# Transformer block: window attention, gated linear attention, and product-key expert layer

A Trainium2 kernel in Tile, and a series of changes to it. Each change is traced through the code, then its result is given.

The kernel streams weight blocks through `Stream`, which splits each into high and low parts so that TensorE can form fp32-like products in PSUM for the two attention branches, the merge and the expert queries. The expert layer then treats the first 160 tokens by row gathers (`gather`) and the other 352 densely over 128 blocks of `U` and `V`, three phases of `h_step` and `v_step`. Dense gates reach DRAM by two routes: one-hot matmuls fill `gd`, and 128 accumulating indirect DMAs (`scatter`) add the last 128 tokens' gates into the zeroed `g3`. The generators `route` and `gather` are stepped between the matmuls by `RS`, `feed` and `pump`, the last against running cost estimates. Tile's tracked dependencies order the buffers, and `after` adds the edges from one head's scatters to the next head and to the load of `g3`.

## The inputs

The reference program's inputs, by name, type and shape:

~~~text
x: float32 [1, 512, 1024]
norm_mix_g: float32 [1, 1024]
w_in: float32 [1, 1024, 6672]
w_gk2: float32 [1, 16, 512]
b_gk: float32 [1, 512]
gla_norm_g: float32 [1, 256]
q_norm_g: float32 [1, 64]
k_norm_g: float32 [1, 64]
attn_sinks: float32 [1, 16]
w_branch_a: float32 [1, 1024, 1024]
w_branch_b: float32 [1, 1024, 1024]
w_out: float32 [1, 1024, 1024]
norm_ffn_g: float32 [1, 1024]
w_peer_q: float32 [1, 1024, 2048]
peer_sub_keys: float32 [1, 8, 2, 128, 128]
peer_u: float32 [1, 16384, 1024]
peer_v: float32 [1, 16384, 1024]
~~~

## The kernel

This version passes the check below. Parts that the changes do not touch are left out, as marked.

~~~python
from contextlib import ExitStack
import numpy as np
import concourse.bass as bass
import concourse.tile as tile
from concourse import mybir
from concourse._compat import with_exitstack
F32 = mybir.dt.float32
F32R = mybir.dt.float32r
BF = mybir.dt.bfloat16
I32 = mybir.dt.int32
U32 = mybir.dt.uint32
AF = mybir.ActivationFunctionType
OP = mybir.AluOpType
AX = mybir.AxisListType
PSUM = bass.MemoryType.PSUM
DRAM = bass.MemoryType.DRAM
D = 1024
T = 512
NT = 4
KB = 8
EPS = 1e-6
NEG = -1e30
SM = dict(gmix=(0, 8), gffn=(8, 16), glag=(16, 18), bgk=(18, 22), qg=(22, 86), kg=(86, 150),
          sink=(150, 166), cos=(166, 198), sin=(198, 230))
NSM = 230
WB = (2, 3)
NGA = 5
NXU = 3
RS = (4, 7, 8, 10, 11, 11, 12, 13, 13, 14, 15, 15, 16, 17, 17, 18, 18, 19, 19, 20, 20, 21, 22, 22, 23, 23, 24, 24)
POOLLO = 8
DS = (1, 3, 5, 7, 9, 11, 13, 16)
LO = ((0, 2, 16, 0), (2, 2, 8, 32), (4, 4, 4, 48), (8, 8, 1, 64))
GH = [[f"gk{h}", f"gq{h}", f"gv{h}", f"gv{h}"] for h in range(4)]
UNITS = (["skv"] * 4 + ["glr"] + ["sq"] * 8 + ["gr"] * 8 + ["gb"] * 8
         + GH[0] + GH[1] + ["wb"] * WB[0] + GH[2] + ["wb"] * (WB[1] - WB[0]) + GH[3] + ["wb"] * (8 - WB[1])
         + ["ga"] * NGA + ["wa", "ga"] * (8 - NGA) + ["wa"] * NGA + ["wo"] * 8 + ["wpq"] * 16)
NB = 128
N0 = 76
NRING = 17
NHR = 9
NOO = 6
AHEAD = 5
LEAD = 25
TAIL = 5
SLACK = 3.0
DUTY = 0.92
NSB = 3
GL = 3
WA = 3
XG = 32
XR = 128 // XG
XS = -(-128 // XR)
XP_ = XG * XR
TG = 128 + XG
TB = 128 - XG
TD = T - TG
CT = 32
NCK = TD // CT
NSC = 128 // CT
NGR = (TD - 128) // 4
CQ = CT // 4
PHASES = [(0, N0)] + [(b, min(b + NRING + NHR, NB)) for b in range(N0, NB, NRING + NHR)]
DENSE = [(kind, b) for lo, hi in PHASES for kind in "UV" for b in range(lo, hi)]
@with_exitstack
def tile_block(ctx, tc, xT, wst, smalls, wgk2, keysT, uT, vv, u_rows, v_rows, out):
    nc = tc.nc
    ctx.enter_context(tc.manual_schedule())
    P = ctx.enter_context(tc.tile_pool(name="keep", bufs=1, side="left"))
    PS = ctx.enter_context(tc.tile_pool(name="psum", bufs=1, space=PSUM))
    sF = ctx.enter_context(ExitStack())
    F = sF.enter_context(tc.tile_pool(name="front", bufs=1, side="right"))
    xt = F.tile([128, KB, T], F32, name="xt", tag="gr")
    sm = P.tile([128, NSM], F32, name="sm")
    nc.sync.dma_start(sm, smalls)
    def S(n):
        return sm[:, SM[n][0]:SM[n][1]]
    ones = F.tile([128, 128], F32, name="ones")
    nc.vector.memset(ones, 1.0)
    eps = P.tile([128, 1], F32, name="eps")
    nc.vector.memset(eps, EPS)
    jp = F.tile([128, 128], I32, name="jp")
    nc.gpsimd.iota(jp, pattern=[[1, 128]], base=0, channel_multiplier=-1)
    ident = P.tile([128, 128], F32, name="ident")
    nc.vector.tensor_scalar(ident, jp, 0.0, None, op0=OP.is_equal)
    DR = ctx.enter_context(tc.tile_pool(name="scratch", bufs=1, space=DRAM))
    g3 = DR.tile([NB // 4 * 128 * 512, 1], F32, name="g3")
    zero = F.tile([128, 128], F32, name="zero")
    nc.gpsimd.memset(zero, 0.0)
    zq = [0]
    def zero_fill():
        if zq[0] < 16:
            nc.sync.dma_start(g3.rearrange("(n p a b) c -> n p a (b c)", n=16, p=128, b=128)[zq[0]],
                              zero[:, None, :].to_broadcast([128, 8, 128]))
            zq[0] += 1
    class Stream:
        def __init__(self, nraw, nsp, ahead):
            self.src, self.raw, self.hi, self.sp = [], {}, {}, {}
            self.nraw, self.nsp, self.ahead = nraw, nsp, ahead
            self.nd = self.nh = self.ns = 0
            self.lo_eng = lambda u: nc.gpsimd
            self.defer, self.goal, self.more = False, 0, 0
        def tile(self, tag, dt, u, n):
            k = u - len(UNITS)
            if k >= 0 and k % (n + 1) == n:
                return Dn.tile([128, 1024], dt, name=f"{tag}{u}", tag=tag + "x", bufs=1)
            return P.tile([128, 1024], dt, name=f"{tag}{u}", tag=tag, bufs=n)
        def dmas(self, n):
            while self.nd < min(n, len(self.src)):
                r = self.tile("raw", F32, self.nd, self.nraw)
# ... lines 110 to 112 left out
        def his(self, n):
            while self.nh < min(n, len(self.src)):
                u = self.nh
                self.dmas(u + 1)
                hi = self.tile("whi", F32R, u, self.nsp)
# ... lines 118 to 120 left out
        def splits(self, n):
            while self.ns < min(n, len(self.src)):
                u = self.ns
                self.his(u + 1)
                r, hi = self.raw.pop(u), self.hi.pop(u)
                lo = P.tile([128, 1024], F32R, name=f"wlo{u}", tag="wlo", bufs=self.nsp)
                self.lo_eng(u).tensor_tensor(lo, r, hi.bitcast(F32), OP.subtract)
                self.sp[u] = (hi, lo)
                self.ns += 1
        def get(self, u):
# ... lines 131 to 135 left out
            self.dmas(u + self.nraw + self.more + 1)
            return self.sp.pop(u)
    st = Stream(3, 3, 2)
    for i in range(len(UNITS)):
# ... lines 140 to 148 left out
    def unit(name):
        assert UNITS[pos[0]] == name, (UNITS[pos[0]], name, pos[0])
        pos[0] += 1
        return st.get(pos[0] - 1)
    mi, nm = [0], [4]
    def mbank(shape=None, dt=F32):
        mi[0] += 1
        return PS.tile(shape or [128, 512], dt, name=f"mm{mi[0]}", tag=f"M{mi[0] % nm[0]}")
    ones_acc = {}
    def split(hi_ap, lo_ap, src, lo_eng=None, hi_eng=None):
        (hi_eng or nc.scalar.copy)(hi_ap, src)
        (lo_eng or nc.gpsimd).tensor_tensor(lo_ap, src, hi_ap.bitcast(F32), OP.subtract)
    def proj(w, act, n=T, c0=0, bank=None, each=None):
        whi, wlo = w
        ahi, alo = act
        ps = bank if bank is not None else mbank()
        whi = whi.rearrange("p (k c) -> p k c", k=KB)
        wlo = wlo.rearrange("p (k c) -> p k c", k=KB)
        for kb in range(KB):
            for i, (a, b) in enumerate(((whi, ahi), (whi, alo), (wlo, ahi))):
                nc.tensor.matmul(ps[:, :n], a[:, kb, :], b[:, kb, c0:c0 + n],
                                 start=(kb == 0 and i == 0), stop=(kb == KB - 1 and i == 2))
            if each is not None:
                each()
        return ps
# ... lines 174 to 186 left out
    def tables(n):
        nc.scalar.preload_act_table_set(n)
    def newton(r, src, sc, m):
        nc.vector.tensor_scalar(m, src, sc, EPS, OP.mult, OP.add)
        nc.vector.tensor_tensor(m, m, r, OP.mult)
        nc.vector.tensor_tensor(m, m, r, OP.mult)
        nc.vector.tensor_scalar(m, m, -0.5, 1.5, OP.mult, OP.add)
        nc.vector.tensor_tensor(r, r, m, OP.mult)
    LNEXP = "natural_log_exp_and_others"
    hhi = P.tile([128, KB, T], F32R, name="hhi", tag="hhi")
    hlo = P.tile([128, KB, T], F32R, name="hlo", tag="hlo")
    sW = ctx.enter_context(ExitStack())
    W = sW.enter_context(tc.tile_pool(name="swa", bufs=1, side="left"))
    Bt = F.tile([128, 4, T], F32, name="Bt", tag="Bt")
    tables(LNEXP)
    st.lo_eng = lambda u: nc.vector if u < 2 else nc.gpsimd
    for kb in range(KB):
        g = S("gmix")[:, kb:kb + 1]
# ... lines 205 to 209 left out
    rb = F.tile([128, T], F32, name="rb", tag="rb")
    rt = F.tile([128, 2, NT], F32, name="rt")
    def x_norm():
        for kb in range(KB):
            s = W.tile([128, T], F32, name="xsq", tag="t2", bufs=6)
# ... lines 215 to 222 left out
        ssq = PS.tile([128, 512], F32, name="ssq", tag="O")
        sst = PS.tile([128, 512], F32, name="sst", tag="PT")
# ... lines 225 to 232 left out
    H = (hhi, hlo)
    mcur = W.tile([128, 128], U32, name="mcur")
    nc.vector.tensor_scalar(mcur, jp, 0.0, None, op0=OP.is_le)
    mprev = W.tile([128, 128], U32, name="mprev")
    nc.vector.tensor_scalar(mprev, jp, 0.0, None, op0=OP.is_gt)
    fcur = W.tile([128, 128], F32, name="fcur")
    nc.vector.tensor_scalar(fcur, jp, 0.0, None, op0=OP.is_ge)
    fprev = W.tile([128, 128], F32, name="fprev")
    nc.vector.tensor_scalar(fprev, jp, 0.0, None, op0=OP.is_lt)
    mbd = F.tile([128, 128], U32, name="mbd")
    nc.vector.tensor_scalar(mbd, jp, 0.0, None, op0=OP.is_ge)
    nc.vector.memset(mbd[0:64, 64:128], 0)
    qg8 = W.tile([128, 64], F32, name="qg8")
    nc.vector.tensor_scalar(qg8, S("qg"), 0.125, None, op0=OP.mult)
    kgq = W.tile([128, 64], F32, name="kgq")
    nc.vector.tensor_copy(kgq[:, 0:16], S("kg")[:, 0:16])
    nc.vector.tensor_tensor(kgq[:, 16:], S("kg")[:, 16:], qg8[:, 16:], OP.mult)
    nsink = W.tile([128, 16], F32, name="nsink")
# ... lines 251 to 253 left out
    qrot = W.tile([128, 4, NT, 8], F32, name="qrot")
# ... lines 255 to 257 left out
    sq = F.tile([128, NT, 1024], F32, name="sqraw", tag="gb")
    sk = W.tile([128, NT, 256], F32, name="skraw")
    sv = W.tile([128, NT, 256], F32, name="sv")
    qT = F.tile([128, KB, T], F32, name="qT", tag="A16")
    kT = W.tile([128, 2, T], F32, name="kT")
    def heads_norm(raw, nt, t, g):
        nh = 8 // nt
        s = W.tile([128, T], F32, name="hsq", tag="t2", bufs=6)
# ... lines 266 to 268 left out
        ss = W.tile([128, 8], F32, name="hss", tag="hss", bufs=4)
        nc.vector.tensor_reduce(ss, s.rearrange("p (h d) -> p h d", d=64), AX.X, OP.add)
        s1 = W.tile([128, 2, 8], F32, name="hsr", tag="hsr", bufs=4)
# ... lines 272 to 278 left out
    def rotate(r4, tabs, nt, nh):
        x1, x2 = r4[:, :, :, 0:8], r4[:, :, :, 8:16]
        tm = [W.tile([128, NT, 8, 8], F32, name=f"rp{i}", tag="rp", bufs=4)[:, 0:nt, 0:nh] for i in range(4)]
# ... lines 282 to 285 left out
    def transpose_to(dst, srcs, tag):
        p = PS.tile([128, 512], F32, name="tp", tag=tag)
        for i, s in enumerate(srcs):
            nc.tensor.transpose(p[:, i * 128:(i + 1) * 128], s, ident)
        nc.scalar.copy(dst, p[:, :len(srcs) * 128].rearrange("p (a b) -> p a b", b=128))
    def q_prep(c):
        def tr(t):
            transpose_to(qT[:, 4 * c:4 * c + 4, t * 128:(t + 1) * 128],
                         [sq[:, t, (4 * c + i) * 128:(4 * c + i + 1) * 128] for i in range(4)], "PT" if t % 2 else "O")
        raw = sq[:, :, c * 512:(c + 1) * 512]
        r4 = raw.rearrange("p t (h d) -> p t h d", d=64)
        ss = W.tile([128, NT, 8], F32, name="qss", tag="qss", bufs=3)
        rr = W.tile([128, NT * 8], F32, name="qsr", tag="qss", bufs=3)
        m_ = W.tile([128, NT * 8], F32, name="qsm", tag="qss", bufs=3)
        for t in range(NT):
            s = W.tile([128, T], F32, name="hsq", tag="t2", bufs=6)
# ... lines 302 to 321 left out
        def tr(t):
            transpose_to(kT[:, :, t * 128:(t + 1) * 128],
                         [sk[:, t, i * 128:(i + 1) * 128] for i in range(2)], "PT" if t % 2 else "O")
# ... lines 325 to 334 left out
    obh = F.tile([128, KB, T], F32R, name="obh", tag="obh")
    obl = F.tile([128, KB, T], F32R, name="obl", tag="obl")
    def fillers():
        while fill:
            fill.pop(0)()
        st.splits(st.goal)
        st.dmas(st.goal + st.nraw - st.ahead)
    def swa():
        st_ = {}
        def a(i):
            t, kvb, hf = i // 4, (i // 2) % 2, i % 2
            sp = PS.tile([128, 2, 2, 256], F32, name="sp", tag="S2")
# ... lines 347 to 356 left out
            m = W.tile([128, 4, 128], F32, name="sm_", tag="t2", bufs=6)
# ... lines 358 to 366 left out
            stt = W.tile([128, 5, 4], F32, name="stt", tag="stt", bufs=4)
# ... lines 368 to 371 left out
            p = W.tile([128, 4, 128], F32, name="p_", tag="t2", bufs=6)
# ... lines 373 to 376 left out
            nc.vector.reciprocal(den, den)
            nc.gpsimd.tensor_tensor(p, p, den[:, :, None].to_broadcast([128, 4, 128]), OP.mult)
            st_[i] = p
        def b(i):
            t = i // 4
            p = st_[i]
            pt = PS.tile([128, 4, 128], F32, name="pt", tag="PT")
            for j in range(4):
                nc.tensor.transpose(pt[:, j], p[:, j], ident)
            pc = W.tile([128, 4, 128], F32, name="pc", tag="pc", bufs=2)
            nc.vector.tensor_tensor(pc, pt, fcur[:, None, :].to_broadcast([128, 4, 128]), OP.mult)
            pp = None
            if t:
                pp = W.tile([128, 4, 128], F32, name="pp", tag="pp", bufs=2)
                nc.vector.tensor_tensor(pp, pt, fprev[:, None, :].to_broadcast([128, 4, 128]), OP.mult)
            st_[i] = (pc, pp)
        def c(i):
            t, kvb, hf = i // 4, (i // 2) % 2, i % 2
            pc, pp = st_.pop(i)
            o = PS.tile([128, 2, 128], F32, name="o_", tag="M3" if i % 2 else "O")
            for q, pr in enumerate((pc, pp)[:1 + min(t, 1)]):
# ... lines 398 to 402 left out
        def d(i, o):
            t, kvb, hf = i // 4, (i // 2) % 2, i % 2
            bs = slice(kvb * 4 + hf * 2, kvb * 4 + hf * 2 + 2)
            ts = slice(t * 128, t * 128 + 128)
            split(obh[:, bs, ts], obl[:, bs, ts], o, lo_eng=nc.vector)
# ... lines 408 to 423 left out
    def step(n=1):
        for _ in range(n):
            while side:
                try:
                    next(side[0])
                    break
                except StopIteration:
                    side.pop(0)
    def flush():
        while side:
            step()
    wait = [0]
    def tick():
        wait[0] -= 1
        while wait[0] <= 0 and side:
            try:
                wait[0] += next(side[0]) or 4
            except StopIteration:
                side.pop(0)
        wait[0] = max(wait[0], 0)
    side.append(x_norm())
    def evac(dst, src, t, dve=None):
        if t % 2 if dve is None else dve:
            nc.vector.tensor_scalar(dst, src, rt[:, 0, t:t + 1], None, op0=OP.mult)
        else:
            nc.scalar.activation(dst, src, AF.Copy, scale=rt[:, 0, t:t + 1])
# ... lines 450 to 459 left out
    glr = W.tile([16, T], F32, name="glr")
    nc.scalar.copy(glr, ps[0:16, :])
    nc.vector.tensor_tensor(glr, glr, rb[0:16, :], OP.mult)
    wg2 = W.tile([16, T], F32, name="wg2")
    nc.sync.dma_start(wg2, wgk2)
    zm = W.tile([128, T], F32, name="zm")
    nc.gpsimd.memset(zm, 1.0)
    nc.gpsimd.memset(zm.rearrange("p (c s) -> p c s", s=64)[:, :, 0:1], 0.0)
    def decay():
        for h in range(4):
            z = PS.tile([128, T], F32, name="z", tag="PT" if h % 2 else "O")
            nc.tensor.matmul(z, wg2[:, h * 128:(h + 1) * 128], glr, start=True, stop=True)
            az = W.tile([128, T], F32, name="az", tag="t2", bufs=6)
# ... lines 473 to 475 left out
            mz = W.tile([128, T], F32, name="mz", tag="t2", bufs=6)
# ... lines 477 to 489 left out
    gr = F.tile([128, KB, T], F32, name="gr", tag="gr")
    NR = 3
    late, fill = [], []
    def gr_act(d):
        fill.append(lambda: nc.scalar.activation(gb[:, d], gr[:, d], AF.Tanh, scale=0.5))
        late.append(d)
    def gr_late():
        while fill:
            fill.pop(0)()
        while late:
            d = late.pop(0)
            nc.vector.scalar_tensor_tensor(gr[:, d], gb[:, d], 1.0, gr[:, d], OP.add, OP.mult)
    for d in range(8):
        w = unit("gr")
        if d == NR:
            flush()
            gb = F.tile([128, KB, T], F32, name="gb", tag="gb")
# ... lines 507 to 513 left out
            gr_act(d)
            if d < 2 * NR:
                gr_act(d - NR)
    for d in range(8):
        w = unit("gb")
        zero_fill()
        zero_fill()
        ps = proj(w, H, each=tick)
        gr_late()
        nc.vector.tensor_tensor(gb[:, d], ps, rb, OP.mult)
        (fill.append if st.defer else lambda f: f())(lambda d=d: nc.scalar.activation(gb[:, d], gb[:, d], AF.Tanh, scale=0.5))
    flush()
    nm[0] = 4
    while fill:
        fill.pop(0)()
    sW.close()
    sG = ctx.enter_context(ExitStack())
    G = sG.enter_context(tc.tile_pool(name="gla", bufs=1, side="right"))
    oT = F.tile([128, 8, T], F32, name="oT", tag="A16")
    am = []
    for i in range(2):
        a_ = G.tile([128, NT, 128], F32, name=f"am{i}")
        nc.gpsimd.memset(a_, 0.0)
        am.append(a_)
    qk, vh = {}, {}
    def rr_step(n=1):
        for _ in range(n):
            if side:
                g = side.pop(0)
                try:
                    next(g)
                    side.append(g)
                except StopIteration:
# ... lines 547 to 549 left out
        def f():
            n[0] += 1
            if n[0] == 4:
                rr_step(1)
        return f
    def gla_units(h):
        for n in ("gk", "gq"):
            w = unit(f"{n}{h}")
            ps = proj(w, H)
            t_ = G.tile([128, T], F32, name=f"{n}{h}", tag=n, bufs=2)
# ... lines 560 to 563 left out
        v = G.tile([128, NT, 256], F32, name=f"v{h}", tag="v", bufs=2)
# ... lines 565 to 572 left out
    SC = 128 ** -0.5
    def gla(h):
        B = Bt[:, h]
# ... lines 576 to 578 left out
        qt = G.tile([128, T], F32, name="qt", tag="qt", bufs=1)
        kt = G.tile([128, T], F32, name="kt", tag="kt", bufs=1)
        tmp = lambda: G.tile([128, T], F32, name="gt", tag="gt", bufs=3)
# ... lines 582 to 587 left out
        nc.scalar.activation(e2, d1, AF.Exp, scale=-1.0 / 16)
        nc.gpsimd.tensor_tensor(kt, k, e2, OP.mult)
        d4 = tmp()
        nc.vector.tensor_tensor(c8(d4), B8[:, :, 63:64].to_broadcast([128, 8, 64]), B8, OP.subtract)
        e3 = tmp()
        nc.scalar.activation(e3, B, AF.Exp, scale=1.0 / 16)
        dd = G.tile([128, 8], F32, name="dd", tag="dd", bufs=2)
# ... lines 595 to 597 left out
        nc.scalar.activation(e4, d4, AF.Exp, scale=1.0 / 16)
        nc.gpsimd.tensor_tensor(k, k, e4, OP.mult)
        dt = G.tile([128, NT], F32, name="dt", tag="dt", bufs=2)
        d2 = dd.rearrange("p (t c) -> p t c", c=2)
        nc.vector.tensor_tensor(dt, d2[:, :, 0], d2[:, :, 1], OP.mult)
        yield
        a = PS.tile([128, 2, NT, 128], F32, name="att", tag="S2")
# ... lines 605 to 610 left out
        A = am[h % 2]
# ... lines 612 to 618 left out
        kp = PS.tile([128, 3, 128], F32, name="kp", tag="PT")
        for t in range(3):
            nc.tensor.transpose(kp[:, t], k[:, t * 128:t * 128 + 128], ident)
        ke = G.tile([128, 3, 128], F32, name="ke", tag="ke", bufs=1)
        nc.scalar.copy(ke, kp)
        yield
        s = PS.tile([128, 4, 256], F32, name="st", tag="S2")
# ... lines 626 to 628 left out
        for t in range(3):
            n = G.tile([128, 256], F32, name="state", tag="state", bufs=3)
# ... lines 631 to 636 left out
        for eb in range(2):
            es = slice(eb * 128, eb * 128 + 128)
            o = PS.tile([128, T], F32, name="og", tag="PT" if eb else "O")
# ... lines 640 to 647 left out
        for eb in range(2):
            s_ = G.tile([128, T], F32, name="gsq", tag="gt", bufs=3)
# ... lines 650 to 653 left out
        ss = PS.tile([128, T], F32, name="gss", tag="PT" if h % 2 else "O")
        nc.tensor.matmul(ss, ones, sqs[0], start=True, stop=True)
        tables(LNEXP)
        r = G.tile([128, T], F32, name="grr", tag="gr_", bufs=1)
        nc.scalar.activation(r, ss, AF.Ln, bias=eps, scale=1.0 / 256)
        nc.scalar.activation(r, r, AF.Exp, scale=-0.5)
        newton(r, ss, 1.0 / 256, G.tile([128, T], F32, name="gl", tag="gt", bufs=3))
# ... lines 661 to 664 left out
    def wb_units(ds):
        for d in ds:
            w = unit("wb")
            ps = proj(w, (obh, obl), each=mid())
            nc.vector.scalar_tensor_tensor(gb[:, d], gb[:, d], 1.0, ps, OP.add, OP.mult)
            yield
# ... lines 671 to 689 left out
    gat = F.tile([128, 4, T], F32, name="gat", tag="Bt")
    def ga_unit(d):
        w = unit("ga")
        ps = proj(w, H, each=mid())
        gas[d] = gat[:, d] if d < 4 else gr[:, d - 4]
        nc.vector.tensor_tensor(gas[d], ps, rb, OP.mult)
    def ga_act(d):
        nc.scalar.activation(gas[d], gas[d], AF.Tanh, scale=0.5)
    oah = F.tile([128, KB, T], F32R, name="oah", tag="obh")
    oal = F.tile([128, KB, T], F32R, name="oal", tag="obl")
    def oa_split(d):
        nc.vector.scalar_tensor_tensor(oT[:, d], gr[:, d], 0.5, oT[:, d], OP.mult, OP.mult)
        split(oah[:, d], oal[:, d], oT[:, d], lo_eng=(nc.vector if d % 2 else nc.gpsimd))
    for d in range(NGA):
        ga_unit(d)
# ... lines 705 to 713 left out
    sG.close()
    sM = ctx.enter_context(ExitStack())
    M = sM.enter_context(tc.tile_pool(name="merge", bufs=1, side="right"))
    mh = P.tile([128, KB, T], F32R, name="mh", tag="hhi")
    ml = P.tile([128, KB, T], F32R, name="ml", tag="hlo")
    mrs = {}
    def wa_unit(d):
        w = unit("wa")
        ps = proj(w, (oah, oal))
        r = M.tile([128, T], F32, name="mr", tag="mr", bufs=8)
        nc.vector.scalar_tensor_tensor(r, gas.pop(d), 1.0, ps, OP.add, OP.mult)
        nc.vector.tensor_tensor(r, r, gb[:, d], OP.add)
        mrs[d] = r
    for d in range(8):
# ... lines 728 to 731 left out
        if d == 6:
            for e in range(7):
                split(mh[:, e], ml[:, e], mrs[e], lo_eng=(nc.vector if e % 2 else nc.gpsimd))
    split(mh[:, 7], ml[:, 7], mrs[7], lo_eng=nc.vector)
    x2 = F.tile([128, KB, T], F32, name="xt2", tag="gr")
    nc.sync.dma_start(x2, xT)
    sM.close()
    bt4 = F.tile([128, 4, T], F32, name="bt4", tag="Bt")
    x1 = F.tile([128, KB, T], F32, name="x1T", tag="A16")
    XP = ctx.enter_context(tc.tile_pool(name="xtok", bufs=1, side="left"))
    ssq = PS.tile([128, 512], F32, name="ssq2", tag="S2")
    xtok = XP.tile([128, D], F32, name="xtok")
    xtk2 = XP.tile([128, D], F32, name="xtk2")
    x1s = DR.tile([128, NT, D], F32, name="x1s")
    x1t = F.tile([128, NT, D], F32, name="x1t", tag="gb")
    sR = ctx.enter_context(ExitStack())
    RA = sR.enter_context(tc.tile_pool(name="work", bufs=1, side="left"))
    def slot(dt=F32, name="oo", n=1024):
        return RA.tile([128, n], dt, name=name, tag="oo", bufs=NOO)
# ... lines 751 to 754 left out
    xuh = F.tile([128, KB, T], F32R, name="xuh", tag="obh")
    xul = F.tile([128, KB, T], F32R, name="xul", tag="obl")
    def x1_tail(d):
        if d >= 6:
            nc.tensor.matmul(ssq, ones, sqs.pop(d), start=(d == 6), stop=(d == 7))
        p = PS.tile([128, NT, 128], F32, name="tp", tag="PT" if d % 2 else "O")
        for t in range(NT):
            nc.tensor.transpose(p[:, t], x1[:, d, t * 128:(t + 1) * 128], ident)
        return p
    for d in range(9):
        if d < 8:
# ... lines 766 to 773 left out
            if 0 < d < 7:
                nc.vector.tensor_tensor(s, s, sqs.pop(d - 1), OP.add)
            sqs[d] = s
        if d:
# ... lines 778 to 780 left out
    xh = P.tile([128, KB, T], F32R, name="xh", tag="hhi")
    xl = P.tile([128, KB, T], F32R, name="xl", tag="hlo")
    tables(LNEXP)
    rb = F.tile([128, T], F32, name="rb2", tag="rb")
# ... lines 785 to 789 left out
    xn0 = F.tile([128, KB, 256], F32, name="xn0", tag="gr")
    XN, XU = (xh, xl), (xuh, xul)
    misc = XP.tile([128, 512], F32, name="misc")
    qpt = [xtk2[:, 0:T], xtk2[:, T:], misc[:, 0:T]]
    hr, qps = {}, {}
    def xn_hi(kb):
        h = bt4[:, kb % 4]
        nc.vector.scalar_tensor_tensor(h, x1[:, kb], S("gffn")[:, kb:kb + 1], rb, OP.mult, OP.mult)
        nc.scalar.copy(xh[:, kb], h)
        hr[kb] = h
    def xn_lo(kb):
        eng = nc.vector if kb in (1, 3, 6) else nc.gpsimd
        eng.tensor_tensor(xl[:, kb], hr[kb], xh[:, kb].bitcast(F32), OP.subtract)
        h = hr.pop(kb)
        nc.scalar.copy(xn0[:, kb, 0:128], h[:, 0:128])
        nc.scalar.copy(xn0[:, kb, 128:128 + XP_].rearrange("p (r t) -> p r t", t=XG),
                       h[:, None, 128:TG].to_broadcast([128, XR, XG]))
    def xtok_fill(dst, c, n, hf):
        p = PS.tile([128, 512], F32, name="tp", tag="PT" if hf else "O")
        for i in range(4):
            nc.tensor.transpose(p[0:n, i * 128:(i + 1) * 128], xn0[:, hf * 4 + i, c:c + n], ident)
        nc.scalar.copy(dst[0:n, hf * 512:(hf + 1) * 512], p[0:n, :])
    def row_tile(name):
        return R.tile([128, D], F32, name=name, tag="er", bufs=4)
# ... lines 814 to 830 left out
    def scores(hp):
        qp = qps.pop(hp)
        sc = PS.tile([128, NT, 128], F32, name="sc", tag="PT" if hp % 2 else "O")
        for t in range(NT):
# ... lines 835 to 837 left out
        if hp % 2:
            h = hp // 2
            cd = cdt[h % 2]
            for a0, na, nb, o in ((0, 2, 16, 0), (2, 2, 8, 32), (4, 4, 4, 48), (8, 8, 1, 64)):
                (nc.vector if h == 7 else nc.gpsimd).tensor_tensor(
                    cd[:, :, o:o + na * nb].rearrange("p t (a b) -> p t a b", b=nb),
                    va[:, :, hh - 1, a0:a0 + na, None].to_broadcast([128, NT, na, nb]),
                    va[:, :, hh, None, 0:nb].to_broadcast([128, NT, na, nb]), OP.add)
    def cands(h):
        top16([(best[:, t, h], posu[:, t, h], cdt[h % 2][:, t], c2t[t]) for t in range(NT)])
    for hp in range(17):
# ... lines 849 to 867 left out
        if hp == NXU - 1:
# ... lines 869 to 871 left out
            Dn = ctx.enter_context(tc.tile_pool(name="dense", bufs=1, side="right"))
            R = sR.enter_context(tc.tile_pool(name="route", bufs=1, side="left"))
            gate = R.tile([128, NT, 8, 16], F32, name="gate")
            best = gate
            idf = R.tile([128, NT, 2, 16, 8], BF, name="idf")
            idd = R.tile([128, NT, 16, 8], BF, name="idd")
            iof = R.tile([128, 128], F32, name="iof")
            nc.gpsimd.iota(iof, pattern=[[1, 128]], base=0, channel_multiplier=0, allow_small_or_imprecise_dtypes=True)
            qb = Dn.tile([128, 4096], F32, name="qb", tag="gbuf", bufs=2)
            qpt = [qb[:, i * T:(i + 1) * T] for i in range(2)]
        if hp == 9:
            c16 = R.tile([128, 16, 8], BF, name="c16")
            clo = R.tile([128, 16, 8], BF, name="clo")
            for c_, steps in ((c16, ((0, 16, 1, 0),)), (clo, LO)):
                for a0, na, st_, b0 in steps:
                    nc.gpsimd.iota(c_[:, a0:a0 + na], pattern=[[st_, na], [0, 8]], base=b0, channel_multiplier=0,
                                   allow_small_or_imprecise_dtypes=True)
    cands(7)
    gd = DR.tile([NB // 4, 128, NCK - NSC, 4 * CT], F32, name="gd")
    hs = DR.tile([N0 - NRING, 128, TD], F32, name="hs")
# ... lines 892 to 900 left out
    pb = R.tile([128, 2, NT, 128], BF, name="pb")
    pbf = pb.rearrange("p s t x -> p s (t x)")
    def kh(v):
        return v.rearrange("p (t k h) -> p t k h", t=NT, h=8)
# ... lines 905 to 916 left out
    def eq_mult(t, sd):
        eq = R.tile([128, 16, 128], BF, name="eq", tag="eq", bufs=1)
# ... lines 919 to 926 left out
    def decode(t):
        ij = R.tile([128, 2, 128], F32, name="ij", tag="ij", bufs=2)
        for sd in range(2):
            eq = eq_mult(t, sd)
            yield
            yield from tree(ij[:, sd], eq)
        gf = gate[:, t].rearrange("p h k -> p k h")
        if t == 0:
            nc.vector.scalar_tensor_tensor(eidx, ij[:, 0], 128.0, ij[:, 1], OP.mult, OP.add)
            nc.vector.tensor_copy(wgt.rearrange("p (k h) -> p k h", h=8), gf)
            return
        if t == 3:
            nc.vector.tensor_copy(w3.rearrange("p (k h) -> p k h", h=8), gf)
            place(ij)
            return
        gk = R.tile([128, 128], F32, name="gkh", tag="gkh")
        nc.vector.tensor_copy(gk.rearrange("p (k h) -> p k h", h=8), gf)
        if t == 1:
            e1 = R.tile([128, 128], I32, name="e1")
            nc.vector.scalar_tensor_tensor(e1, ij[:, 0], 128.0, ij[:, 1], OP.mult, OP.add)
            for r in range(XR):
                rs, n = slice(r * XG, (r + 1) * XG), min(XS, 128 - r * XS)
                nc.sync.dma_start(eid2[rs, 0:n], e1[0:XG, r * XS:r * XS + n])
                nc.sync.dma_start(wgt2[rs, 0:n], gk[0:XG, r * XS:r * XS + n])
        yield
        p = PS.tile([128, 3, 128], F32, name="ijp", tag="PT")
        for i, s_ in enumerate((ij[:, 0], ij[:, 1], gk)):
            nc.tensor.transpose(p[:, i], s_, ident)
        ijg = R.tile([128, 3, 128], F32, name="ijg", tag="ijg", bufs=2)
        nc.scalar.copy(ijg, p)
        ijgs[t] = ijg
    addr = XP.tile([128, 128], I32, name="addr")
    w3 = XP.tile([128, 128], F32, name="w3")
    gap = XP.tile([1, 1], F32, name="gap")
    scs, heads = [], [[] for _ in range(8)]
    def place(ij):
        r4 = R.tile([128, 128], I32, name="r4")
        tk = R.tile([128, 4], I32, name="tk")
        nc.gpsimd.iota(tk[:, 0:1], pattern=[[0, 1]], base=0, channel_multiplier=1)
        nc.vector.tensor_scalar(tk[:, 1:2], tk[:, 0:1], 96, None, OP.bitwise_and)
        tf = R.tile([128, 4], F32, name="tf")
        nc.vector.tensor_copy(tf[:, 0:2], tk[:, 0:2])
        nc.vector.scalar_tensor_tensor(tf[:, 2:3], tf[:, 1:2], 3.0, tf[:, 0:1], OP.mult, OP.add)
        nc.vector.tensor_copy(r4, ij[:, 0])
        nc.vector.tensor_scalar(r4, r4, 3, None, OP.bitwise_and)
        a = ij[:, 1]
        nc.vector.scalar_tensor_tensor(a, ij[:, 0], 32.0, a, OP.mult, OP.add)
        nc.vector.tensor_scalar(a, a, 512.0, tf[:, 2:3], OP.mult, OP.add)
        f = R.tile([128, 128], F32, name="pf")
        nc.vector.tensor_copy(f, r4)
        nc.vector.scalar_tensor_tensor(addr, f, 32.0 - 16384.0, a, OP.mult, OP.add)
    def scatter(h, k):
        c = k * 8 + h
        nc.gpsimd.memset(gap, 0.0)
        i = nc.gpsimd.indirect_dma_start(
            out=g3, out_offset=bass.IndirectOffsetOnAxis(ap=addr[:, c:c + 1], axis=0), in_=w3[:, c:c + 1],
            in_offset=None, compute_op=OP.add).ins
        tc.declare_no_dep(i, group=f"head{h}", reason="a token's experts differ within a head")
        tc.add_to_no_dep_group(f"head{h}", i)
        heads[h].append(i)
        if h and k == 0:
            after(i, h - 1)
        pool[0] += 1.13
    def after(i, h):
        for o in heads[h]:
            tc.add_manual_dep(i, o.name, mybir.DependencyInfo(mybir.DependencyClass.Sync, mybir.DependencyReason.DATA),
                              reason="the same place can be another head's")
    ijgs, hot, gbs = {}, {}, {}
    pe, dve, dma, pool = [0.0], [0.0], [0.0], [0.0]
    gout = []
    def xfer(us):
        dma[0] += us / DUTY
    def onehot(n):
        t, t0 = divmod(TG + 4 * n, 128)
        ijg = ijgs[t]
        o = slot(F32, "oh").rearrange("p (s k x) -> p s k x", s=2, k=4)
        nc.vector.tensor_tensor(o[:, 0], iof[:, None, :].to_broadcast([128, 4, 128]),
                                ijg[:, 1, t0:t0 + 4][:, :, None].to_broadcast([128, 4, 128]), OP.is_equal)
        for k in range(4):
            nc.vector.tensor_scalar(o[:, 1, k], iof, ijg[:, 0, t0 + k:t0 + k + 1], ijg[:, 2, t0 + k:t0 + k + 1],
                                    OP.is_equal, OP.mult)
        hot[n] = o
    def gmm(n):
        c, q = divmod(n, CQ)
        if gout:
            gout.pop(0)()
        if q == 0:
            gbs[c] = Dn.tile([128, 128, CT], F32, name="gbuild", tag="gbuf", bufs=2)
        o = hot.pop(n)
        p = PS.tile([128, 4, 128], F32, name="gp", tag=("M2", "M3", "O")[n % 3])
        for k in range(4):
            nc.tensor.matmul(p[:, k], o[:, 0, k], o[:, 1, k], start=True, stop=True)
        nc.scalar.copy(gbs[c].rearrange("p i t -> p t i")[:, q * 4:q * 4 + 4, :], p)
        if q == CQ - 1:
            g = gbs.pop(c).rearrange("p (q i) t -> p q (i t)", i=4)
            def put(x):
                nc.sync.dma_start(gd[x:x + 4, :, c].rearrange("q j x -> j q x"), g[:, x:x + 4])
                xfer(0.9)
            gout.extend([lambda x=x: put(x) for x in range(0, 32, 4)])
    def route():
# ... lines 1027 to 1033 left out
        mx = R.tile([128, 32], F32, name="gmax")
# ... lines 1035 to 1038 left out
        pos_ = positions()
        next(pos_)
        dve[0] += 4.5
        yield
        next(pos_, None)
        dve[0] += 3.5
        yield
        d1 = decode(1)
        for c in (2.4, 0.9, 0.5, 2.7, 0.9, 0.5):
            next(d1)
            dve[0] += c
            yield
        ss = R.tile([128, 32], F32, name="gsum")
        nc.vector.tensor_reduce(ss, b32, AX.X, OP.add)
        nc.vector.reciprocal(ss, ss)
        nc.vector.tensor_tensor(b32, b32, ss[:, :, None].to_broadcast([128, 32, 16]), OP.mult)
        next(d1)
        dve[0] += 2.8
        yield
        d3 = decode(3)
        for c in (2.4, 0.9, 0.5, 2.7, 0.9, 0.5):
            next(d3)
            dve[0] += c
            yield
        next(d3, None)
        dve[0] += 2.8
        scs.extend((h, k) for h in range(8) for k in range(16))
        yield
        d0 = decode(0)
        for c in (2.4, 0.9, 0.5, 2.7, 0.9, 0.5):
            next(d0)
            dve[0] += c
            yield
        next(d0, None)
        dve[0] += 0.5
        next(d1, None)
        for i in range(AHEAD):
            onehot(i)
            dve[0] += 1.62
            yield
        dec = None
        for i in range(NGR):
            t = (TG + 4 * i) // 128 + 1
            k = i - (128 * (t - 1) - TG) // 4 if t > 2 else i
            if t < NT - 1 and k in DS:
                if k == DS[0]:
                    dec = decode(t)
                next(dec, None)
                dve[0] += 1.15
            if i + AHEAD < NGR:
                onehot(i + AHEAD)
                dve[0] += 1.62
            gmm(i)
            pe[0] += 0.896
            yield
        while gout:
            gout.pop(0)()
    late, early, acc2 = [False], [0], []
    sel = XP.tile([128, XG], F32, name="sel")
    nc.gpsimd.tensor_tensor(sel, ident[:, 0:XG], ident[:, XG:2 * XG], OP.add)
    for r in range(2, XR):
        nc.gpsimd.tensor_tensor(sel, sel, ident[:, r * XG:(r + 1) * XG], OP.add)
    nc.gpsimd.memset(misc[:, 384:384 + 2 * XS], 0.0)
    def gather():
        steps = ([("u", s_) for s_ in range(128)] + [("x", s_) for s_ in range(XS)]
                 + [("v", s_) for s_ in range(128)] + [("y", s_) for s_ in range(XS)])
        rows, grp, gk, n = {}, None, 4, 0
        act = {"u": (hd, wgt, xtok, eidx), "x": (hd2, wgt2, xtk2, eid2)}
        for k, (kind, s_) in enumerate(steps):
            while n < min(len(steps), k + (5 if late[0] else 4)):
                for _ in range(4 if late[0] else 1):
                    if n == len(steps):
                        break
                    if late[0]:
                        if gk == 4:
                            grp, gk = Dn.tile([128, 4, D], F32, name="rows", tag="gbuf", bufs=2), 0
                        rows[n] = grp[:, gk]
                        gk += 1
                    else:
                        rows[n] = row_tile("row")
                        early[0] = n + 1
                    kn, sn = steps[n]
                    m = 128 if kn in "uv" else XP_
                    nc.gpsimd.indirect_dma_start(
                        out=rows[n][0:m, :], out_offset=None, in_=u_rows if kn in "ux" else v_rows,
                        in_offset=bass.IndirectOffsetOnAxis(ap=(eidx if kn in "uv" else eid2)[0:m, sn:sn + 1], axis=0))
                    n += 1
                    pool[0] += 1.13
            m = 128 if kind in "uv" else XP_
            cur = rows.pop(k)[0:m, :]
            if kind in act:
                h_, _, x_, _ = act[kind]
                nc.vector.scalar_tensor_tensor(cur, cur, 1.0, x_[0:m, :], OP.mult, OP.mult,
                                               accum_out=h_[0:m, s_:s_ + 1])
            else:
                h_, w_ = (hd, wgt) if kind == "v" else (hd2, wgt2)
                if s_ == 0:
                    nc.scalar.activation(h_[0:m, :], h_[0:m, :], AF.Gelu)
                    nc.vector.tensor_tensor(w_[0:m, :], w_[0:m, :], h_[0:m, :], OP.mult)
                    acc = Lt.tile([128, D], F32, name="acc" + kind)
                    if kind == "v":
                        nc.sync.dma_start(acc, x1s[:, 0])
                if kind == "y" and s_ == 0:
                    nc.vector.tensor_scalar(acc[0:m, :], cur, w_[0:m, 0:1], None, op0=OP.mult)
                else:
                    nc.vector.scalar_tensor_tensor(acc[0:m, :], cur, w_[0:m, s_:s_ + 1], acc[0:m, :], OP.mult, OP.add)
                if kind == "v" and s_ == 127:
                    nc.sync.dma_start(out[0:128, :], acc)
            dve[0] += 1.31 if kind in "vy" else 1.2
            xfer(1.27)
            if k + 1 == early[0]:
                early[0] = 0
            yield
        acc2.append(acc)
    ring, gts, wrs, ws, accs = {}, {}, {}, {}, {}
    later = []
    def get(kind, b):
        assert DENSE[pos[0] - base] == (kind, b)
        pos[0] += 1
        xfer(1.27)
        return st.get(pos[0] - 1)
    def spilled(b):
        return NRING <= b < N0
    def h_step(b, each=None):
        w = get("U", b)
        bank = PS.tile([128, 512], F32, name="hp", tag=f"M{b % 2}")
        ps = proj(w, XN, n=TD, c0=TG, bank=bank, each=each)
        if spilled(b):
            g = Dn.tile([128, TD], F32, name="hw", tag="hw", bufs=3)
        elif b < N0 or (b - N0) % (NRING + NHR) < NRING:
            g = ring[b] = Dn.tile([128, TD], F32, name="ring", tag="ring", bufs=NRING)
        else:
            g = ring[b] = Lt.tile([128, TD], F32, name="hr", tag="hr", bufs=NHR)
# ... lines 1172 to 1176 left out
        for f in later[:2]:
            f()
        del later[:2]
    def h_load(b):
        if spilled(b):
            ring[b] = Lt.tile([128, TD], F32, name="hr", tag="hr", bufs=NHR)
            nc.sync.dma_start(ring[b], hs[b - NRING])
            xfer(0.5)
    def g_load(q):
        g = Lt.tile([128, NCK, 4 * CT], F32, name="gt", tag="gt", bufs=2)
        nc.sync.dma_start(g[:, 0:NCK - NSC], gd[q])
        i = nc.sync.dma_start(g[:, NCK - NSC:], g3.rearrange("(q p x) c -> q p (x c)", p=128, x=512)[q]).ins
        if q == 0:
            assert not scs
            after(i, 7)
        xfer(1.8)
        gts[q] = g
    def w_a(b):
# ... lines 1195 to 1197 left out
        wr = Lt.tile([128, TD], F32, name="wr", tag="wr", bufs=3)
        nc.vector.tensor_tensor(wr.rearrange("p (c t) -> p c t", t=CT),
                                ring.pop(b).rearrange("p (c t) -> p c t", t=CT), g, OP.mult)
        dve[0] += (2 * TD + 200) / 960
        hi = Lt.tile([128, TD], F32R, name="wh", tag="wh", bufs=5)
        nc.scalar.copy(hi, wr)
        wrs[b] = (wr, hi)
    def w_b(b):
        wr, hi = wrs.pop(b)
        lo = Lt.tile([128, TD], F32R, name="wl", tag="wl", bufs=4)
        nc.vector.tensor_tensor(lo, wr, hi.bitcast(F32), OP.subtract)
        ws[b] = (hi, lo)
# ... lines 1210 to 1215 left out
    def v_step(b, first, last):
        w = get("V", b)
        for c in range(8) if first else range(7, -1, -1):
            v_mm(c, b, w, first, last)
        ws.pop(b)
        pe[0] += 24 * (TD / 2400 + 0.014)
    base = len(UNITS)
    def lo_eng(u):
        if u - base < POOLLO:
            return nc.gpsimd
        dve[0] += 1.142
        return nc.vector
    st.lo_eng, st.more = lo_eng, 1
# ... lines 1229 to 1231 left out
    def feed():
        due[0] += per
        while due[0] >= 1:
            due[0] -= 1
            next(r_, None)
    def pump():
        for x in (dve, dma, pool):
            x[0] = max(x[0], pe[0] - SLACK)
        while side and max(dve[0], dma[0], pool[0]) < pe[0] + SLACK:
            step()
    def sum_phase(ph):
        def add(c, src):
            nc.vector.tensor_tensor(yT[:, c], yT[:, c], src, OP.add)
            dve[0] += 0.47
        for c in (7, 6):
            if ph:
                t = Lt.tile([128, TD], F32, name="ev", tag="wr", bufs=3)
                nc.scalar.copy(t, accs[c][:, 0:TD])
                later.append(lambda c=c, t=t: add(c, t))
            else:
                nc.scalar.copy(yT[:, c], accs[c][:, 0:TD])
        for c in range(5, -1, -1):
            a = accs[c][:, 0:TD]
            later.append(lambda c=c, a=a: add(c, a) if ph else nc.scalar.copy(yT[:, c], a))
    def finish(c):
        z = yT[:, c]
        nc.vector.tensor_tensor(z, z, accs[c][:, 0:TD], OP.add)
        def tr():
            p = PS.tile([128, 4, 128], F32, name="yt", tag=BANKS[c])
# ... lines 1261 to 1273 left out
    BANKS = ("S2", "S2", "PT", "O", "M2", "M3", "M0", "M1")
    for ph, (b0, b1) in enumerate(PHASES):
        for b in range(b0, b1):
# ... lines 1277 to 1281 left out
            h_step(b, feed if LEAD <= b < N0 - TAIL else None)
            if b == RS[0]:
                dve[0] = 27.0
            for _ in range(RS.count(b)):
                next(r_)
            if b == RS[-1]:
                side.append(gather())
            if b == N0 - TAIL - 1:
# ... lines 1290 to 1295 left out
                Lt = ctx.enter_context(tc.tile_pool(name="late", bufs=1, side="right"))
                yT = Lt.tile([128, 8, TD], F32, name="yT")
            if b == N0 - GL:
                g_load(0)
                g_load(1)
            for x in scs[:NSB]:
                scatter(*x)
            del scs[:NSB]
            if b >= RS[-1]:
                pump()
        while later:
            later.pop(0)()
        big = PS.tile([128, 2, 512], F32, name="oacc", tag="S2")
        for c, tg in enumerate(BANKS):
            accs[c] = big[:, c] if c < 2 else PS.tile([128, 512], F32, name="oa", tag=tg)
# ... lines 1311 to 1314 left out
        for b in range(b0, b1 - 2 if end else b1):
# ... lines 1316 to 1324 left out
            if b == NB - 6:
                flush()
                xr = Dn.tile([128, 4, D], F32, name="xr", tag="gbuf", bufs=2)
# ... lines 1328 to 1334 left out
    for c in range(7, -1, -1):
# ... lines 1336 to 1338 left out
        if len(trs) > 2:
            trs.pop(0)()
        if c == 3:
            for hf in range(2):
                ch = slice(hf * 512, (hf + 1) * 512)
                ps = PS.tile([128, 512], F32, name="xo", tag=f"M{1 - hf}")
# ... lines 1345 to 1349 left out
def layout(inputs):
    f = np.float32
    A = {k: np.asarray(v) for k, v in inputs.items()}
# ... lines 1353 to 1362 left out
    def ws(w):
        n = w.shape[1] // 128
        return w.reshape(8, 128, n, 128).transpose(2, 1, 0, 3).reshape(n, 128, 1024)
    def tm(w, kk):
        n = w.shape[1]
        return w.reshape(8 // kk, kk, 128, n).transpose(0, 2, 1, 3).reshape(8 // kk, 128, kk * n)
# ... lines 1369 to 1389 left out
    U, V = A["peer_u"][0], A["peer_v"][0]
    C = np.ascontiguousarray
# ... lines 1392 to 1402 left out
def kernel(**inputs):
# ... lines 1404 to 1407 left out
    for name, a in layout(inputs).items():
        arrays[f"in_{name}_dram"] = a
        args.append(nc.dram_tensor(f"in_{name}_dram", a.shape, mybir.dt.from_np(a.dtype), kind="ExternalInput").ap())
    args.append(nc.dram_tensor("out_0_dram", (T, D), F32, kind="ExternalOutput").ap())
# ... lines 1412 to 1416 left out
~~~

## The check

Each version is built for the chip and then run in the instruction-level simulator with its race detector on. The run must end, and the outputs must be finite and agree with the reference within bounds. A version can fail by a data race (a PSUM bank conflict among them), a semaphore race, a deadlock, NaN or inf, wrong values, a read of memory that it has not written, or a refusal by the build. The simulator fills memory that was never written with NaN and refuses most reads of bytes that still belong to an earlier tile. Tile gives a tile its slot at its first write; tiles of one tag take their slots in the order in which the code first writes them, while other ready work may be reordered; a deadlock over slots is found when the kernel is built.

## Change 1, to the kernel above

~~~diff
--- before.py
+++ after.py
@@ -1237,6 +1237,9 @@
     def pump():
         for x in (dve, dma, pool):
             x[0] = max(x[0], pe[0] - SLACK)
+        for _ in range(NSB):
+            if scs:
+                scatter(*scs.pop(0))
         while side and max(dve[0], dma[0], pool[0]) < pe[0] + SLACK:
             step()
     def sum_phase(ph):
@@ -1298,9 +1301,6 @@
             if b == N0 - GL:
                 g_load(0)
                 g_load(1)
-            for x in scs[:NSB]:
-                scatter(*x)
-            del scs[:NSB]
             if b >= RS[-1]:
                 pump()
         while later:
~~~

The draining of `scs` moves from the loop over the blocks into `pump`, which now issues up to `NSB` scatters before it steps `side`. Two things are to be checked: whether `scs` is empty when `g_load(0)` reaches `assert not scs`, and whether each head's scatters into `g3` are still issued in the order that `after` and `heads` rely on.

`scs` is filled once, with 8 × 16 = 128 pairs. Counting the printed yields and the one left out of `route`, `scs.extend` runs in the seventeenth `next(r_)`, and the sixteenth and seventeenth entries of `RS` are both 18. `pump` is called under `if b >= RS[-1]:`, so from `b` = 24. At `NSB = 3` the list needs 43 calls, and the 43rd falls at `b` = 66. `g_load(0)` runs at `N0 - GL` = 73, so `assert not scs` finds an empty list.

`scs.pop(0)` takes from the front, and all sixteen `k` of a head were added before the next head. When `(h, 0)` is issued, `heads[h - 1]` holds 16 DMAs, even where a head ends inside one call. `after(i, h - 1)` ties it to each. By the Trainium skill's page "DMA: Bandwidth & Descriptors", such a wait is made on the issuing sequencer, so the head's other fifteen stand behind it on GPSIMD. `g_load(0)` calls `after(i, 7)` with head 7 fully recorded. The `gather` steps that follow in `pump` fill row tiles and leave `g3` alone, so the heads stay ordered.

Verdict: it passes the check.

Result: the version passed the check.

## Change 2, on top of change 1

~~~diff
--- before.py
+++ after.py
@@ -1301,6 +1301,9 @@
             if b == N0 - GL:
                 g_load(0)
                 g_load(1)
+            for x in scs[:NSB]:
+                scatter(*x)
+            del scs[:NSB]
             if b >= RS[-1]:
                 pump()
         while later:
~~~

The block loop again issues up to `NSB` scatters itself, in addition to those that `pump` issues. Two things are to be checked: whether every entry of `scs` is issued exactly once and in head order across the two places, and whether `gather`, paced by `pool`, still finishes its early rows in `R` before that pool is closed.

The loop issues `scs[:NSB]` and then removes the same three with `del scs[:NSB]`; `scatter` itself never changes `scs`. `pump` then pops the pairs that follow. By the printed yields the list is filled at `b` = 18, so passes 18 to 23 issue 18 pairs. From 24 each pass issues 3 + 3 = 6, and the remaining 110 take 19 passes, to `b` = 42, well before `g_load(0)` at 73. Both places take from the front, so all 128 go once and in head order, and `heads[h - 1]` holds 16 when `(h, 0)` calls `after`.

Six scatters add 6.78 to `pool[0]` in a pass, against 3.39, so `pump` can step `gather` less often. The rows outstanding do not depend on that pace. While `late[0]` is false, step `k` holds rows `k` to `k + 3`, four tiles for `bufs=4`; `rows.pop(k)` takes one, and `early[0]` = `k + 4` marks the last. At any yield at most three early rows are left, as in the version it starts from. `flush()` at `NB - 6` runs whatever steps remain.

Verdict: it passes the check.

Result: the version passed the check.

## Change 3, to the kernel above

~~~diff
--- before.py
+++ after.py
@@ -516,8 +516,6 @@
                 gr_act(d - NR)
     for d in range(8):
         w = unit("gb")
-        zero_fill()
-        zero_fill()
         ps = proj(w, H, each=tick)
         gr_late()
         nc.vector.tensor_tensor(gb[:, d], ps, rb, OP.mult)
@@ -739,6 +737,7 @@
     bt4 = F.tile([128, 4, T], F32, name="bt4", tag="Bt")
     x1 = F.tile([128, KB, T], F32, name="x1T", tag="A16")
     XP = ctx.enter_context(tc.tile_pool(name="xtok", bufs=1, side="left"))
+    DR = ctx.enter_context(tc.tile_pool(name="scratch", bufs=1, space=DRAM))
     ssq = PS.tile([128, 512], F32, name="ssq2", tag="S2")
     xtok = XP.tile([128, D], F32, name="xtok")
     xtk2 = XP.tile([128, D], F32, name="xtk2")
~~~

Both `zero_fill` calls leave the `gb` loop, and a second DRAM pool is bound to `DR` before `x1s` is made. Two things are to be checked: whether all sixteen parts of `g3` are zeroed before the first `scatter` accumulates into it, and whether `x1s`, `gd` and `hs` in the second pool share no bytes with `g3`.

`g3` has 32 · 128 · 512 = 2,097,152 elements. Each `zero_fill` writes one of sixteen parts of 128 · 8 · 128 = 131,072, and the two calls in the eight passes over `gb` made exactly the sixteen. With both gone, `zq[0]` stays 0 and `zero` is never copied out. The only other writers of `g3` are the 128 scatters, which use `compute_op=OP.add`: they touch at most 128 · 128 = 16,384 elements and add `w3` to what is there. In the simulator that is NaN, and NaN plus a weight is NaN.

The second pool is entered through `ctx`, so the first stays open, and the name `g3` still means the tile made in it. `x1s`, `gd` and `hs` lie in the other open pool and share no bytes with it.

The break comes at `g_load(0)`, which copies the first 128 × 512 = 65,536 elements of `g3` into `g[:, NCK - NSC:]`. Every one is NaN, and these are the gates that `w_a` multiplies by. On a chip the sums would start from whatever HBM held, which is wrong as well.

Verdict: it produces NaN or inf.

Result: the version produced NaN or inf.

~~~text
NonfiniteError: g3_79 has 65536 nan elements, 100%
~~~

## Change 4, to the kernel above

~~~diff
--- before.py
+++ after.py
@@ -977,7 +977,6 @@
         nc.vector.scalar_tensor_tensor(addr, f, 32.0 - 16384.0, a, OP.mult, OP.add)
     def scatter(h, k):
         c = k * 8 + h
-        nc.gpsimd.memset(gap, 0.0)
         i = nc.gpsimd.indirect_dma_start(
             out=g3, out_offset=bass.IndirectOffsetOnAxis(ap=addr[:, c:c + 1], axis=0), in_=w3[:, c:c + 1],
             in_offset=None, compute_op=OP.add).ins
~~~

`scatter` no longer writes `gap` on GPSIMD ahead of each indirect DMA. Two things are to be checked: whether the dependencies added by `after` alone keep one head's accumulates into `g3` behind the previous head's, and whether the scatters of one head, now back to back and exempt from tracking, never name the same element of `g3`.

The memset wrote `gap`, which no line reads, and named neither `addr`, `w3` nor `g3`; it carried no dependency of the scatters. Unwritten, `gap` now takes no slot. For `(h, 0)` with `h` above 0 the call `after(i, h - 1)` adds a `Sync` edge from each of sixteen recorded DMAs. The Trainium skill's page "DMA: Bandwidth & Descriptors" says a semaphore wait is made on the issuing sequencer before dispatch, so the head's other fifteen scatters stand behind that wait. `g_load(0)` waits for head 7 in the same way.

Write a token as 32c + r. `place` forms `tf[:, 2:3]` = 3 · 96-masked token + token = 128c + r. With row i and column j of the expert, `addr` comes to 65536 · (i >> 2) + 512j + 128c + 32 · (i & 3) + r. The fields do not overlap, and every value stays below 2^24, exact in fp32. Equal addresses thus need the same token and the same expert. One scatter holds 128 different tokens, and a head's candidates list each rank pair once, 32 + 16 + 16 + 8 = 72 pairs, so its sixteen picks differ.

Verdict: it passes the check.

Result: the version passed the check.
